# A change to a kernel

A Trainium2 kernel in raw Bass. Each change is traced through the code before it is run; then its result is given, and at the end why.

## The inputs

From the reference program:

~~~python
D_MODEL = 1024
BATCH = 1
SEQ = 512
DEPTH = 2
DEC_BATCH = 8
DEC_SEQ = 16
PAST_LEN = 256
CHUNK = 64
Q_BLOCK = 128
EPS = 1e-6
FOX_HEADS = 6
FOX_DIM = 64
FOX_W = FOX_HEADS * FOX_DIM
DSA_HEADS = 4
DSA_DIM = 64
DSA_W = DSA_HEADS * DSA_DIM
IDX_HEADS = 8
IDX_DIM = 32
TOPK_MAX = 256
MLA_HEADS = 6
MLA_Q_LORA = 256
MLA_KV_LORA = 128
MLA_NOPE = 64
MLA_ROPE = 32
MLA_V = 64
MLA_W = MLA_HEADS * MLA_V
ROPE_THETA = 10000.0
REL_BUCKETS = 32
REL_MAX_DIST = 128
D_FF = -(-8 * D_MODEL // (3 * 256)) * 256
IN_SPLITS = (FOX_W, FOX_W, FOX_W, FOX_HEADS,
             DSA_W, DSA_DIM, DSA_DIM, IDX_HEADS * IDX_DIM, IDX_DIM, IDX_HEADS,
             MLA_Q_LORA, MLA_KV_LORA, MLA_ROPE)
D_IN = sum(IN_SPLITS)
kernel_name = 'hybrid_streaming_encoder_step'
~~~

The reference program's inputs, by name, type and shape:

~~~text
x_prompt: float32 [1, 512, 1024]
x_sample: float32 [8, 16, 1024]
cache_fox_k: float32 [2, 8, 256, 6, 64]
cache_fox_v: float32 [2, 8, 256, 6, 64]
cache_fox_logf: float32 [2, 8, 256, 6]
cache_dsa_k: float32 [2, 8, 256, 64]
cache_dsa_v: float32 [2, 8, 256, 64]
cache_idx_k: float32 [2, 8, 256, 32]
cache_mla_ckv: float32 [2, 8, 256, 128]
cache_mla_kpe: float32 [2, 8, 256, 32]
rel_bias: float32 [32, 4]
norm_mix: float32 [2, 1024]
w_in: float32 [2, 1024, 2254]
fox_gq: float32 [2, 64]
fox_gk: float32 [2, 64]
fox_bf: float32 [2, 6]
dsa_gq: float32 [2, 64]
dsa_gk: float32 [2, 64]
idx_gk: float32 [2, 32]
mla_gqa: float32 [2, 256]
mla_wqb: float32 [2, 256, 576]
mla_gqn: float32 [2, 64]
mla_gqr: float32 [2, 32]
mla_gkv: float32 [2, 128]
mla_gkr: float32 [2, 32]
mla_wkvb: float32 [2, 128, 768]
mla_gkn: float32 [2, 64]
w_fox_out: float32 [2, 384, 1024]
w_dsa_out: float32 [2, 256, 1024]
w_mla_out: float32 [2, 384, 1024]
w_gate: float32 [2, 1024, 3072]
w_o: float32 [2, 1024, 1024]
norm_ffn: float32 [2, 1024]
w_ffn_in: float32 [2, 1024, 5632]
w_ffn_out: float32 [2, 2816, 1024]
~~~

## The kernel

This version passes the check below. Parts that the changes do not touch are left out, as marked.

~~~python
from contextlib import ExitStack
import concourse.bass as bass
from concourse import mybir
F32 = mybir.dt.float32
F32R = mybir.dt.float32r
BF16 = mybir.dt.bfloat16
ALU = mybir.AluOpType
ACT = mybir.ActivationFunctionType
AX = mybir.AxisListType
P = 128
D, DEPTH, SEQ, DECB, DECT, PAST = 1024, 2, 512, 8, 16, 256
FH, DH, MH, IH = 6, 4, 6, 8
HD, IDM, ROPE = 64, 32, 32
QL, KVL = 256, 128
DFF = 2816
TT = (SEQ + DECB * DECT) // P
PT_TILES = SEQ // P
NTOK = TT * P
HALF = NTOK // 2
KD = D // P
# ... lines 21 to 27 left out
GROUPS = [(1158, 384), (1542, 296), (0, 384), (384, 384), (768, 390), (1838, 416)]
FF_GROUPS = [8, 8, 6]
C_IN = 0
C_GATE = C_IN + 4 * len(GROUPS)
# ... lines 32 to 68 left out
for _n, _w in (("ident", P), ("ones", P), ("tri", P), ("btri", P), ("suffix", P), ("fchunk", P), ("fdec", P), ("delta", DECT), ("bsel", DECB), ("cos", TT * ROPE),
# ... lines 70 to 75 left out
for _n, _w in (("eye", P), ("causal", P), ("chunk", P), ("mfox", 240), ("mall", 240), ("rsel", DECB * HD), ("gsel", FH * P), ("fsel", 4 * FH * DECT)):
# ... lines 77 to 88 left out
DSA_ITEMS = [("dsa", h, t) for t in range(PT_TILES) for h in range(DH)] + [("dsas", None, b) for b in range(DECB)]
# ... lines 90 to 148 left out
HOME = {
# ... lines 150 to 155 left out
    "gnorm": 40960, "g1": 40960, "ff_act": 45056, "act": 47616, "kf": 47616, "g3": 48640, "rope_new": 52224,
    "qzm": 52736, "wz": 53760, "ktb0": 53760, "rope_past1": 55040, "ctb1": 57088, "g6": 56320, "p_d": 57856, "mv": 60032, "g7": 64000,
# ... lines 158 to 173 left out
    def __init__(self, sem, per_layer=0, credit=0):
        self.sem, self.per_layer, self.credit = sem, per_layer, credit
    def at(self, layer, n):
        return layer * self.per_layer + (self.credit + n)
def build_program(nc, io):
    ctx = ExitStack()
    with ctx:
        def sig(name, per_layer=0, credit=0):
            return Signal(ctx.enter_context(nc.semaphore(name)), per_layer, credit)
# ... lines 183 to 187 left out
        def place(name, shape, off, dt=F32):
            return nc.alloc_sbuf_tensor_at(name, shape, dt, offset=off)
# ... lines 190 to 201 left out
        def home(name, shape, dt=F32, of=None, off=0):
            at = r_pool + HOME[of or name] + off
            width = 2 if dt == BF16 else 4
            for n in shape[1:]:
                width *= n
            assert at + width <= nc.sbuf_usable_end, name
            return place(name, shape, at, dt)
# ... lines 209 to 223 left out
        gcol = place("gcol", [P, 5], r_gc)
        pen_streams = place("pen_streams", [P, PAST + P], r_pen, BF16)
        ssq = place("ssq", [P, RSLOT, 18], r_ss)
        rsq = place("rsq", [P, RSLOT, 18], r_rs)
        mx = place("mx", [P, 6, 4], r_sm)
        mhalf = place("mhalf", [P, 18], r_sm + 96)
        lnss = place("lnss", [P, 8], r_sm + 192)
        lnr = place("lnr", [P, 8], r_sm + 224)
        w8 = place("w8", [P, DECB], r_w8)
        top8 = place("top8", [P, 8], r_w8 + 32)
        x_sb = home("x_sb", [P, TT, D])
        xn = home("xn", [P, 2, D])
        gnorm = home("gnorm", [P, D])
# ... lines 237 to 242 stand in the diff
        ff_act = home("ff_act", [P, NTOK])
        raw += [home(f"raw{k}", [P, 1024], F32, "rx", 4096 * (k - 2)) for k in (2, 3)]
        h_full = [home(f"h_full{k}", [P, 4, NTOK], F32, "act", KD * NTOK * 4 * k + 4 * NTOK * 4) for k in range(2)]
        th_hi = home("th_hi", [P, 4, 4, HALF], F32R, "th")
        th_lo = home("th_lo", [P, 4, 4, HALF], F32R, "th", 16 * HALF * 4)
        w_sums = home("w_sums", [P, SUMS, 512], F32, "sums")
        part = home("part", [P, 3, HALF], F32, "ub")
        op_hi = [home(f"op_hi{k}", [P, 512], F32R, "sx", 4096 * k) for k in range(3)]
        op_lo = [home(f"op_lo{k}", [P, 512], F32R, "sx", 4096 * k + 2048) for k in range(3)]
        for k in range(2):
            for n, w in ((0, r_w + 8192), (1, r_w + 16384)):
                op_hi.append(place(f"op_hi{3 + 2 * k + n}", [P, 512], w + 4096 * k, F32R))
                op_lo.append(place(f"op_lo{3 + 2 * k + n}", [P, 512], w + 4096 * k + 2048, F32R))
# ... lines 256 to 258 left out
        p_d = home("p_d", [P, TT, 384])
# ... lines 260 to 321 left out
        bias = home("bias", [P, DH, 512])
        biasd = home("biasd", [DH * DECT, 384])
        zd = home("zd", [P, 2, DH * DECT])
# ... lines 325 to 331 left out
            return masks[0:rows, at + a:at + (w if b is None else b)]
        def gn(name):
            at, w = GAIN[name]
            return gains[:, at:at + w]
        def pen_of(t, a, b):
            return pen[:, PEN_AT[t] + a:PEN_AT[t] + b]
        ps = ctx.enter_context(nc.psum_tensor("ps", [P, 8, 512], F32))
        ident = cst("ident")
        STORED = 16 * TT
        chunk_landed = [sig(f"chunk_landed{k}", 16 * LANDED_IN_ALL[k]) for k in range(4)]
        hi_made, lo_made, w_used = sig("hi_made", MADE_IN_ALL), sig("lo_made", MADE_IN_ALL, 2), sig("w_used", MADE_IN_ALL, 2)
        h_copied, h_summed, t_made, th_made, th_split = sig("h_copied", 4), sig("h_summed", 2), sig("t_made", 4), sig("th_made", 4), sig("th_split", 4)
        first_out = sig("first_out", len(FAST))
        sums_made, part_made, silu_half = sig("sums_made", SUMS * len(FAST)), sig("part_made", 5 * len(FAST)), sig("silu_half", len(FAST))
# ... lines 346 to 351 stand in the diff
        ln_sum, ln_root, ln_xn = (sig(n, 2 * TT) for n in ("ln_sum", "ln_root", "ln_xn"))
        ln_tr, ln_hi, ln_lo = (sig(n, 4 * TT) for n in ("ln_tr", "ln_hi", "ln_lo"))
        row_groups = len(GROUPS) + 2 + 2 * len(FF_GROUPS)
        tile_done, proj_out = sig("tile_done", row_groups * (TT - 1)), sig("proj_out", len(GROUPS) * TT)
        x_added = sig("x_added", (2 + 2 * len(FF_GROUPS)) * TT, TT)
        y_done, mix_ready, y_used = sig("y_done", 2 * KD), sig("mix_ready", KD), sig("y_used", 3 * KD)
        g_done, g_moved, g_out = (sig("g_done", GATE_HALVES // 2), sig("g_moved", GATE_HALVES),
                                  [sig(f"g_out{k}", 16 * 3 * GATE_KEPT) for k in range(2)])
        g_in, g_ready, acc_made, mix_half = sig("g_in", 16 * GATE_KEPT), sig("g_ready", KD), sig("acc_made", KD), sig("mix_half", KD)
        at_hi, at_lo, vd_made = sig("at_hi", 1), sig("at_lo", 3), sig("vd_made", 1)
        plain_made, plain_high = sig("plain_made", FF_PLAIN), sig("plain_high", FF_PLAIN)
        silu_ready, act_ready = sig("silu_ready", DFF // P, 2), sig("act_ready", DFF // P, 2)
        sq_sum, sq_root = (sig(n, len(ROOT_WIDTHS)) for n in ("sq_sum", "sq_root"))
        it_scores, it_max, it_exp, it_sum, it_tr, it_pt, it_pv, it_out = (
# ... lines 366 to 381 left out
        pen_ready, bias_in = sig("pen_ready", PT_TILES), sig("bias_in", 16 * 3 * DH)
        store_fox, store_mla, store_dsa = sig("store_fox", 3 * STORED), sig("store_mla", 2 * STORED), sig("store_dsa", 3 * STORED)
        dve_tick, pe_tick, pool_tick, sp_tick = (sig(n) for n in ("dve_tick", "pe_tick", "pool_tick", "sp_tick"))
        def rows_bcast(ap, n):
            return bass.AP(tensor=ap.tensor, offset=ap.offset, ap=[list(ap.ap[0]), [0, n]] + [list(x) for x in ap.ap[1:]])
        def cols_bcast(ap, n):
            return bass.AP(tensor=ap.tensor, offset=ap.offset, ap=[list(x) for x in ap.ap] + [[0, n]])
        def stepped(ap, step, n):
            return bass.AP(tensor=ap.tensor, offset=ap.offset, ap=[list(ap.ap[0]), [step, n], list(ap.ap[-1])])
        def item_shape(i):
            kind, h, t = ALL_ITEMS[i]
            rows = {"foxs": 96, "mlas": 96, "dsas": DH * DECT}.get(kind, P)
# ... lines 394 to 397 left out
        def own_heads(at, b, src, pairs):
            cols = slice(SEQ + DECT * b, SEQ + DECT * b + DECT)
            return [(at[HD * e:HD * e + HD, 0:pairs, cols], stepped(src[HD * e:HD * e + HD, DECT * e:DECT * e + DECT], 2 * DECT, pairs))
                    for e in range(2)]
        SCALE = {"fox": HD ** -0.5, "mla": MD ** -0.5, "dsa": HD ** -0.5}
        y_rows = [io["y_prompt"].rearrange("b (t p) d -> (b t) p d", p=P)[t, :, :] for t in range(PT_TILES)]
        y_rows.append(io["y_sample"].rearrange("b s d -> (b s) d"))
        x_rows = [io["x_prompt"].rearrange("b (t p) d -> (b t) p d", p=P)[t, :, :] for t in range(PT_TILES)]
        x_rows.append(io["x_sample"].rearrange("b s d -> (b s) d"))
        def out_rows(name, layer, t):
            if t < PT_TILES:
                a = io["p_" + name]
                return a[layer, 0, t * P:(t + 1) * P]
# ... lines 411 to 417 stand in the diff
        gate_first = lambda c: raw[raw_slot(c)][:, 0:512]
        gate_second = lambda c: raw[raw_slot(c)][:, 512:1024]
        up_first = lambda c: raw[raw_slot(c + 1)][:, 0:512]
        up_second = lambda c: raw[raw_slot(c + 1)][:, 512:1024]
        T_AT = ((0, 0, 0), (1, 0, HALF), (2, 1, HALF), (3, 1, 0))
        T_COPIED = 3
        FIRST_PARTS = (slice(0, 2 * P), slice(2 * P, NTOK))
        first_bank = lambda q: 2 * q + 6
        bank_base = lambda q, j: first_bank(q) + 4 * (j % 2)
        block = ctx.enter_context(nc.Block())
        def own_wait(eng, tick):
# ... lines 429 to 440 stand in the diff
                    own_wait(sp, sp_tick)
                    sp.dma_start(raw[slot][:, 0:width], io["weights"][layer, c, :, 0:width]).then_inc(chunk_landed[slot].sem, 16)
                def load_gains(layer):
                    sp.dma_start(gains[:, :], io["gains"][layer].partition_broadcast(P)).then_inc(gains_in.sem, 16)
# ... lines 445 to 452 stand in the diff
                def past(name, b):
                    return io["cache_" + name][L, b].rearrange("(j p) n -> p j n", p=P)
                def all_past(name):
                    return io["cache_" + name][L].rearrange("b (j p) n -> p b j n", p=P)
                for c in range(4 if L else 2, C_GATE):
                    chunk(c, c % 2, 2 * GROUPS[c // 4][1])
                    if c == 3 and L == 0:
                        load_gains(0)
                        sp.dma_start(masks_f32[:, :], io["masks"]).then_inc(masks_in.sem, 16)
                    if c == 8:
                        sp.wait_ge(w_used.sem, w_used.at(L, 2))
                        own_wait(sp, sp_tick)
                        sp.dma_start(lf_past[:, :, :, :], io["cache_fox_logf"][L]).then_inc(lf_in.sem, 16)
                    if c == 5:
                        sp.dma_start(wkv[:, :, :].rearrange("p h d -> p (h d)"), io["mla_wkvb"][L]).then_inc(wq_in.sem, 16)
                        sp.dma_start(wqb[:, :, :], io["mla_wqb"][L].rearrange("(k p) n -> p k n", p=P)).then_inc(wq_in.sem, 16)
                    if c == 4:
                        if L == 0:
# ... lines 471 to 474 left out
                            sp.dma_start(io["bias_rows"].rearrange("h p n -> p h n"), bvec[:, :, :]).then_inc(tab_saved.sem, 16)
# ... lines 476 to 479 left out
                        sp.dma_start(iktb[:, :, :], io["cache_idx_kt"][L]).then_inc(iktb_in.sem, 16)
                for c in (C_GATE, C_GATE + 1, C_GATE + 2):
                    chunk(c, c % 2)
                sp.wait_ge(dsa_ready.sem, dsa_ready.at(L, TT))
                own_wait(sp, sp_tick)
                for t in range(TT):
                    sp.dma_start(out_rows("dsa_k", L, t), p_d[:, t, 256:320]).then_inc(store_dsa.sem, 16)
                    sp.dma_start(out_rows("dsa_v", L, t), p_d[:, t, 320:384]).then_inc(store_dsa.sem, 16)
# ... lines 488 to 497 left out
                def gate_store(k):
# ... lines 499 to 501 left out
                    sp.dma_start(io["gates"][m // 3, :, m % 3, half * HALF:(half + 1) * HALF], gst[:, half, :]).then_inc(g_out[half].sem, 16)
                for k in range(GATE_FIRST):
                    gate_store(k)
                    if k == 1:
                        chunk(C_GATE + 3, 1)
                    if k == 4:
                        chunk(C_GATE + 4, 0)
# ... lines 509 to 513 left out
                def fox_keys(b):
                    sp.dma_start(ktb[b % 4][:, :, :], io["cache_fox_kt"][L, b].rearrange("(r p) n -> p r n", p=P)).then_inc(ktb_in[b % 4].sem, 16)
                def latents(b):
                    sp.dma_start(ctb[b % 4][:, :], io["cache_mla_ckvt"][L, b]).then_inc(ctb_in[b % 4].sem, 16)
                def rope_keys(b):
                    sp.dma_start(rope_past[b % 4][:, :], io["cache_mla_kpet"][L, :, b, :]).then_inc(rope_in[b % 4].sem, 16)
                def bias_tables():
                    rows = io["bias_rows"]
                    for h in range(DH):
                        at = lambda off, ap: bass.AP(tensor=rows.tensor, offset=h * P * NTOK + off, ap=ap)
# ... lines 524 to 528 left out
                def gates_back(n):
                    sp.dma_start(graw[n][:, :, :], io["gates"][n]).then_inc(g_in.sem, 16)
                for step in range(N_ITEMS + 2):
                    if step == 0:
                        for k in range(1, GATE_FIRST // 2):
                            chunk(C_GATE + 4 + k, k % 2)
# ... lines 535 to 581 left out
                    if step == 71:
# ... lines 583 to 586 left out
                        sp.dma_start(ktbd[0][:, :, :], io["cache_dsa_kt"][L, :, 0:4, :]).then_inc(ktbd_in[0].sem, 16)
                        sp.dma_start(dv_past[:, :, :, :], all_past("dsa_v")).then_inc(dv_in.sem, 16)
                    if step == 73:
                        sp.wait_ge(tp_out.sem, tp_out.at(L, JOB["mla_streams", 0] + 1))
                        own_wait(sp, sp_tick)
                        sp.dma_start(ktbd[1][:, :, :], io["cache_dsa_kt"][L, :, 4:8, :]).then_inc(ktbd_in[1].sem, 16)
# ... lines 593 to 600 left out
                    for k in GATES_IN[step - 1] if step else ():
# ... lines 602 to 604 left out
                        if half:
                            chunk(C_GATE + 4 + m, m % 2)
                for n in range(KD - 2):
                    chunk(C_OUTS + 4 + n, n % 2)
# ... lines 609 to 618 left out
                sp.dma_start(gnorm[:, :], io["norms"][2 * L + 1].partition_broadcast(P)).then_inc(gnorm_in.sem, 16)
                for c in range(C_O + 2, C_FF):
                    chunk(c, c % 2)
                def ff_chunk(c):
# ... lines 623 to 632 left out
                    sp.dma_start(raw[raw_slot(c)][:, :], io["weights"][L, c]).then_inc(chunk_landed[raw_slot(c)].sem, 16)
                for c in range(C_FF, CHUNKS):
                    ff_chunk(c)
                sp.wait_ge(ln_xn.sem, ln_xn.at(L, 2 * TT))
                own_wait(sp, sp_tick)
                sp.dma_start(gnorm[:, :], io["norms"][2 * L + 2].partition_broadcast(P)).then_inc(gnorm_in.sem, 16)
                if L + 1 < DEPTH:
                    load_gains(L + 1)
                    for c in range(4):
                        chunk(c, c % 2, 2 * GROUPS[0][1], L + 1)
                for t in range(TT):
                    sp.wait_ge(x_added.sem, x_added.at(L, 7 * TT + t + 1))
                    own_wait(sp, sp_tick)
                    sp.dma_start(y_rows[t], x_sb[:, t, :]).then_inc(y_out.sem, 16)
            sp.wait_ge(y_out.sem, 16 * TT * DEPTH)
            sp.wait_ge(gnorm_in.sem, 16 * (2 * DEPTH + 1))
# ... lines 649 to 657 stand in the diff
            pe.wait_ge(ident_in.sem, 16)
            def w_of(c):
                high, low = split_of(c)
                return (high, 0), (high, 1), (low, 0)
            for L in range(DEPTH):
                def norm_transposes(q, t, L=L):
# ... lines 664 to 671 stand in the diff
                            last = pe.transpose(ps[:, norm_bank(q, j), k * P:(k + 1) * P],
                                                xn[:, t % 2, (4 * half + k) * P:(4 * half + k + 1) * P], ident)
                        last.then_inc(ln_tr.sem, 1)
                def row_part(c, width, x_pair, k0, first, last, bank, t):
                    for kk in range(2):
                        for n, (w, x) in enumerate(w_of(c)):
                            mm = pe.matmul(ps[:, bank % 8, 0:width], x_pair[x][:, k0 + kk, t * P:(t + 1) * P],
                                           w[:, kk * width:(kk + 1) * width],
                                           start=first and kk == 0 and n == 0, stop=last and kk == 1 and n == 2)
                    if t == TT - 1:
                        mm.then_inc(w_used.sem, 1)
                    elif last:
                        mm.then_inc(tile_done.sem, 1)
# ... lines 685 to 702 left out
                def gate_half(k):
# ... lines 704 to 708 left out
                    for kk in range(KD):
                        for n, (w, x) in enumerate(w_of(C_GATE + m)):
                            mm = pe.matmul(ps[:, 5, 0:HALF], w[:, kk * P:(kk + 1) * P], h_pair[x][:, kk, half * HALF:(half + 1) * HALF],
                                           start=kk == 0 and n == 0, stop=kk == KD - 1 and n == 2)
                    mm.then_inc((g_done, w_used)[half].sem, 1)
                def column_tile(pair, c, w0, nk, x_pair):
                    for kk in range(nk):
                        for n, (w, x) in enumerate(w_of(c)):
                            for half in range(2):
                                mm = pe.matmul(ps[:, 2 * pair + half, 0:HALF],
                                               w[:, (w0 + kk) * P:(w0 + kk + 1) * P],
                                               x_pair[x][:, kk, half * HALF:(half + 1) * HALF],
                                               start=kk == 0 and n == 0, stop=kk == nk - 1 and n == 2)
                    return mm
                if L == 0:
                    pe.wait_ge(tab_late.sem, 1)
                    norm_transposes(0, 0)
# ... lines 726 to 732 stand in the diff
                    for k in range(2):
# ... lines 734 to 739 stand in the diff
                for c in range(2, C_GATE):
                    g, k = divmod(c, 4)
                    row_chunk(c, GROUPS[g][1], h_pair, 2 * k, k == 0, k == 3, TT * g, lambda t: proj_bank_free(TT * g + t))
                def bank_of(j):
                    if j >= 2:
                        pe.wait_ge(tp_out.sem, tp_out.at(L, j - 1))
                    return 6 + j % 2
                def moved(j):
                    pe.wait_ge(tp_out.sem, tp_out.at(L, j))
                    own_wait(pe, pe_tick)
                def transposes(j, blocks):
                    bank = bank_of(j)
                    own_wait(pe, pe_tick)
# ... lines 753 to 756 left out
                def block(a, n):
                    return bass.AP(tensor=a.tensor, offset=a.offset + n * P, ap=[list(a.ap[0]), [1, P]])
                def pair_scores(i):
# ... lines 760 to 767 left out
                    for e in range(2):
                        r = slice(HD * e, HD * e + HD)
                        mm = pe.matmul(ps[:, (i + e) % 3, 0:width], q[r, t * P:(t + 1) * P], k[r, 0:width], start=True, stop=not masked)
                        if not masked:
                            mm.then_inc(it_scores.sem, 1)
# ... lines 773 to 776 left out
                    if masked:
                        for e in range(2):
                            pe.matmul(ps[:, (i + e) % 3, t * P:width], msk("eye"), msk("causal" if kind == "fox" else "chunk"),
                                      start=False, stop=True).then_inc(it_scores.sem, 1)
                def scores(i):
# ... lines 782 to 793 left out
                    if kind == "mla":
                        pe.matmul(out, qt[:, h, t * P:(t + 1) * P], kt[:, h, 0:width], start=True, stop=False)
                        mm = pe.matmul(ps[:, bank, t * P:width], msk("eye"), msk("chunk"), start=False, stop=True)
                    elif kind in ("foxs", "mlas"):
# ... lines 798 to 819 left out
                        mm = pe.matmul(ps[0:rows, bank, new], msk("eye", 0, rows, rows),
                                       msk("mfox" if kind == "foxs" else "mall", 112 - 16 * t, 240 - 16 * t, rows),
                                       start=False, stop=True)
                    else:
# ... lines 824 to 830 left out
                        mm = pe.matmul(out, msk("rsel", HD * t, HD * (t + 1)), pen_streams[:, :], start=False, stop=True)
                    mm.then_inc(it_scores.sem, 1)
# ... lines 833 to 846 left out
                def pair_values(i):
# ... lines 848 to 854 left out
                    for j in range(blocks):
                        for e in range(2):
                            v = {"fox": lambda: p_v[:, j, HD * (h - 1 + e):HD * (h + e)], "mla": lambda: mv[:, j, h - 1 + e, :],
                                 "dsa": lambda: v_dsa[:, j, :]}[kind]()
                            mm = pe.matmul(ps[HD * e:HD * e + HD, bank, 0:P], v, probs_t[:, (i - 1 + e) % 4, j * P:(j + 1) * P],
                                           start=j == 0, stop=j == blocks - 1)
                    mm.then_inc(it_pv.sem, 2)
                def values(i):
# ... lines 863 to 877 left out
                    for j in range(blocks):
                        first, last = j == 0, j == blocks - 1
                        if kind == "foxs":
                            for pair in range(FH // 2):
                                v = block(vc[s][:, j, :] if j < 2 else p_v[:, TT - 1, :], pair)
                                r = slice(32 * pair, 32 * pair + 32)
                                mm = pe.matmul(ps[r, 4, 0:P], pt[:, j * P + 32 * pair:j * P + 32 * pair + 32], v, start=first, stop=last)
                        if kind == "mlas":
                            c = ckvc[:, t, j, :] if j < 2 else ckv_new[:, :]
                            mm = pe.matmul(ps[0:96, 4, 0:KVL], pt[:, j * P:j * P + 96], c, start=first, stop=last)
                        if kind == "dsas":
                            v = dv_past[:, t, j, :] if j < 2 else v_dsa[:, TT - 1, :]
                            mm = pe.matmul(ps[0:rows, 4, 0:HD], pt[:, j * P:j * P + rows], v, start=first, stop=last)
                    mm.then_inc(it_pv.sem, 1)
                def beside(kind, n):
# ... lines 893 to 904 left out
                    if kind == "mla_expand":
                        moved(JOB["mla_latent", n] + 1)
                        for half in range(2):
                            bank = bank_of(j + half)
                            for k in range(2):
                                mm = pe.matmul(ps[:, bank, 0:288], ct[:, s, k, :], wqb[:, k, 288 * half:288 * half + 288],
                                               start=k == 0, stop=k == 1)
                            mm.then_inc(tp_done.sem, 1)
# ... lines 913 to 928 left out
                    if kind in ("foxs_out", "mlas_out", "dsas_out"):
                        i, rows = {"foxs_out": (I_FOXS, 96), "mlas_out": (I_MLAS, 96), "dsas_out": (I_DSAS, DH * DECT)}[kind]
                        pe.wait_ge(it_out.sem, it_out.at(L, i + n + 1))
                        transposes(j, [av[0:rows, s, :]])
                    if kind == "mla_streams":
                        moved(JOB["mlas_out", DECB - 1] + 1)
                        bank = bank_of(j)
                        for h in range(MH):
                            e, pair = h % 2, h // 2
                            mm = pe.matmul(ps[HD * e:HD * e + HD, bank, pair * P:(pair + 1) * P], wkv[:, h, HD:2 * HD], olt[:, h, :],
                                           start=True, stop=True)
                        mm.then_inc(tp_done.sem, 1)
# ... lines 941 to 951 left out
                pe.wait_ge(proj_out.sem, proj_out.at(L, TT * (len(GROUPS) - 1)))
                pe.wait_ge(dsa_ready.sem, dsa_ready.at(L, TT))
                for t in DSA_ORDER:
                    j = JOB["dsa", t]
                    transposes(j, [p_d[:, t, n * P:(n + 1) * P] for n in range(2)])
                    transposes(j + 1, [block(bkrep[:, t, :, :], 0), p_i[:, t, 0:P], p_i[:, t, P:2 * P], block(ikrep[:, t, :, :], 0)])
                    if t == 0:
                        pe.wait_ge(proj_out.sem, proj_out.at(L, TT * len(GROUPS)))
# ... lines 960 to 962 left out
                for t in range(PT_TILES):
                    terms = [("tri", t)] + [("ones", j) for j in range(t)]
                    for n, (m, j) in enumerate(terms):
                        mm = pe.matmul(ps[0:102, bank, t * P:(t + 1) * P], lfr[:, j, :], cst(m), start=n == 0, stop=n == len(terms) - 1)
                mm.then_inc(tp_done.sem, 1)
# ... lines 968 to 971 left out
                for half in range(2):
                    at = PAST * half
                    pe.matmul(ps[0:120, bank, at:at + P], lf_past[:, half, 0, :], cst("suffix"), start=True, stop=False)
                    pe.matmul(ps[0:120, bank, at:at + P], lf_past[:, half, 1, :], cst("ones"), start=False, stop=True)
                    mm = pe.matmul(ps[0:120, bank, at + P:at + PAST], lf_past[:, half, 1, :], cst("suffix"), start=True, stop=True)
                mm.then_inc(tp_done.sem, 1)
# ... lines 978 to 986 left out
                def index_scores(i):
                    if i == 0:
                        pe.wait_ge(zi_ready.sem, zi_ready.at(L, 1))
                        pe.wait_ge(iktb_in.sem, iktb_in.at(L, 16))
                        pe.wait_ge(proj_out.sem, proj_out.at(L, TT * len(GROUPS)))
# ... lines 992 to 996 left out
                    for j in range(4):
                        r = slice(IDM * j, IDM * j + IDM)
                        mm = pe.matmul(ps[:, j, PAST:PAST + P], zi[r, i, :], xt13[r, 2, SEQ:NTOK], start=False, stop=True)
                    mm.then_inc(ix_done.sem, 4)
                def index_sums(i):
# ... lines 1002 to 1004 left out
                    for j in range(4):
                        r = slice(32 * j, 32 * j + 32)
                        mm = pe.matmul(ps[r, 4, 0:PAST + P], wz[:, 2 * j + i, r], relus[:, j, :], start=i == 0, stop=i == 1)
                    mm.then_inc(ix_dec.sem, 4)
# ... lines 1009 to 1041 left out
                for n in range(KD):
                    c = C_OUTS + n
                    pe.wait_ge(lo_made.sem, lo_made.at(L, c + 1))
                    for j, (w0, k0, nk) in enumerate(BRANCHES):
# ... lines 1046 to 1050 left out
                        mm = column_tile(i % 4, c, w0, nk, (h_hi[:, k0:k0 + nk, :], h_lo[:, k0:k0 + nk, :]))
                        mm.then_inc((y_done, y_done, w_used)[j].sem, 1)
# ... lines 1053 to 1068 left out
                pe.wait_ge(ln_lo.sem, ln_lo.at(L, 2 * TT + 4))
                for part, cols in enumerate(FIRST_PARTS):
                    for u in range(2):
                        if part == 0:
                            pe.wait_ge(lo_made.sem, lo_made.at(L, MADE[C_FF + u]))
                        for kk in range(KD):
                            if part == 0 and kk == 4:
                                norm_transposes(1, 3 + u)
                            for n, (w, x) in enumerate(w_of(C_FF + u)):
                                mm = pe.matmul(ps[:, (6 + 2 * u + part) % 8, 0:cols.stop - cols.start], w[:, kk * P:(kk + 1) * P],
                                               h_pair[x][:, kk, cols], start=kk == 0 and n == 0, stop=kk == KD - 1 and n == 2)
                        if part:
                            mm.then_inc(w_used.sem, 1)
                    pe.wait_ge(ln_lo.sem, ln_lo.at(L, 4 * TT))
# ... lines 1083 to 1089 left out
                def product(c, i, bank, first):
                    pe.wait_ge(lo_made.sem, lo_made.at(L, BASE[c] + i + 1))
                    for kk in range(4):
# ... lines 1093 to 1096 left out
                        mm = pe.matmul(ps[:, bank, 0:HALF], op_lo[i][:, a], x_hi, start=False, stop=kk == 3, skip_group_check=not first)
                    mm.then_inc(w_used.sem, 1)
# ... lines 1099 to 1135 left out
                            pe.wait_ge(x_added.sem, x_added.at(L, added + n - 7))
                    for og in range(2):
                        for k in range(nk // 2):
                            if og == 0 and k == nk // 2 - 1:
                                pe.wait_ge(act_ready.sem, act_ready.at(L, j0))
                                own_wait(pe, pe_tick)
                            if q == len(FF_GROUPS) - 1 and og and k == nk // 2 - 2:
                                last_two(ROWS[q][-2], 512, act_pair, 2 * k, first_bank(q) + TT,
                                         lambda: norm_transposes(0, 0, L + 1) if L + 1 < DEPTH else None)
                                break
                            row_chunk(ROWS[q][nk // 2 * og + k], 512, act_pair, 2 * k, k == 0, k == nk // 2 - 1,
                                      first_bank(q) + TT * og, lambda t: act_bank_free(TT * og + t))
        @block.scalar
        def _(act):
# ... lines 1150 to 1155 stand in the diff
                    if c not in AHEAD:
                        act.wait_ge(w_used.sem, w_used.at(L, c - 3 if c < 4 else c - 1 if c < C_FF else MADE[c - 4]))
                    copy(split_of(c)[0][:, 0:width], raw[raw_slot(c)][:, 0:width]).then_inc(hi_made.sem, 1)
                def norm_hi(q):
                    def mean_square(t):
                        if q + L == 0:
                            act.wait_ge(x0_in[t].sem, 16)
                        else:
                            act.wait_ge(x_added.sem, x_added.at(L, TT + t + 1 if q else t + 1 - TT))
                        if t:
                            act.wait_ge(ln_sum.sem, ln_sum.at(L, TT * q + t))
                        act.activation(x_squares[:, :], x_sb[:, t, :], ACT.Square, scale=D ** -0.5,
                                       accum_out=lnss[:, t:t + 1]).then_inc(ln_sum.sem, 1)
                    ahead = 2 if q + L == 0 else 3
                    for t in range(ahead):
# ... lines 1171 to 1173 left out
                        if t == 0 and q == 0 and L:
                            hi(1, 1, 2 * GROUPS[0][1])
                    if q + L == 0:
# ... lines 1177 to 1180 left out
                        hi(0, 0, 2 * GROUPS[0][1])
                    for j in range(2 * TT):
# ... lines 1183 to 1186 left out
                        if j == 1 and q + L == 0:
                            hi(1, 1, 2 * GROUPS[0][1])
                        if half and t + ahead < TT:
                            mean_square(t + ahead)
                        if q and half and t >= T_COPIED:
                            act.wait_ge(ln_lo.sem, ln_lo.at(L, 2 * TT + j + 1))
# ... lines 1193 to 1195 left out
                if L:
                    hi(0, 0, 2 * GROUPS[0][1])
                norm_hi(0)
                act.wait_ge(y_out.sem, y_out.at(L, 0))
                proj = [lambda t: p_d[:, t, :], lambda t: p_i[:, t, :], lambda t: p_qk[:, t, 0:384],
                        lambda t: p_qk[:, t, 384:768], lambda t: p_v[:, t, :], lambda t: p_m[:, t, :]]
                for g, (_, width) in enumerate(GROUPS):
                    for k in range(4):
                        c = 4 * g + k + 1
                        if c > 1:
                            hi(c, c % 2, 2 * GROUPS[c // 4][1] if c < C_GATE else 1024)
# ... lines 1207 to 1475 left out
                for q, nk in enumerate(FF_GROUPS):
# ... lines 1477 to 1487 left out
                                act.activation(sg[:, jg % 2, 0:HALF], ps[:, bank % 8, 0:HALF], ACT.Silu).then_inc(silu_half.sem, 1)
                            if j + 1 < nk:
                                operand_hi(c + 2, i, BASE[c] + i + 1)
                            elif i == 4:
                                row_hi(ROWS[q][0], BASE[c] + 5)
                        act.wait_ge(part_made.sem, part_made.at(L, 5 * s + 5))
                        act.activation(sg[:, jg % 2, HALF:NTOK], part[:, 0, :], ACT.Silu).then_inc(silu_ready.sem, 1)
                    row_hi(ROWS[q][1], BASE[STEPS[q][-1]] + PRODUCTS)
                    for c in ROWS[q][2:]:
                        row_hi(c, MADE[c - 2])
                    if q + 1 < len(FF_GROUPS):
                        c = STEPS[q + 1][0]
                        for i in range(PRODUCTS):
# ... lines 1501 to 1506 stand in the diff
            pool.wait_ge(const_made.sem, 1)
            for L in range(DEPTH):
                def norm_roots():
                    for t in range(TT):
                        pool.wait_ge(ln_sum.sem, ln_sum.at(L, t + 1))
                        pool.tensor_tensor(lnss[:, t:t + 1], lnss[:, t:t + 1], lnss[:, 7:8], ALU.add)
                        pool.drain()
                        pool.tensor_tensor(lnr[:, t:t + 1], lnss[:, t:t + 1], mhalf[:, 0:1], ALU.pow).then_inc(ln_root.sem, 1)
                norm_roots()
                pool.wait_ge(ln_xn.sem, ln_xn.at(L, TT))
                pool.memset(wz[:, :, :], 0.0)
                pool.drain()
                pool.memset(zi[:, :, :], 0.0).then_inc(fills_made.sem, 1)
# ... lines 1520 to 1524 left out
                for n, width in enumerate(ROOT_WIDTHS):
                    if n == 1:
                        pool.wait_ge(proj_out.sem, proj_out.at(L, TT))
                        pool.tensor_copy(v_dsa[:, :, :], p_d[:, :, 320:384]).then_inc(vd_made.sem, 1)
# ... lines 1529 to 1556 left out
                for half in range(2):
                    k = slice(4 * half, 4 * half + 4)
                    pool.wait_ge(ln_lo.sem, ln_lo.at(L, 2 * TT + half + 1))
# ... lines 1560 to 1565 left out
                        pool.wait_ge(ln_tr.sem, ln_tr.at(L, 4 * TT))
                        pool.wait_ge(w_used.sem, w_used.at(L, MADE[C_FF + 1]))
                    else:
                        pool.wait_ge(lo_made.sem, lo_made.at(L, BASE[FAST[s - 1]] + 4))
                    pool.tensor_tensor(w_sums[:, 0, :], up_first(c), up_second(c), ALU.add).then_inc(sums_made.sem, 1)
                    pool.drain()
                    pool.tensor_tensor(w_sums[:, 1, :], w_sums[:, 0, :], gate_first(c), ALU.subtract).then_inc(sums_made.sem, 1)
                    pool.drain()
                    pool.tensor_tensor(w_sums[:, 2, :], gate_first(c), up_first(c), ALU.subtract).then_inc(sums_made.sem, 1)
                    if s:
                        pool.wait_ge(lo_made.sem, lo_made.at(L, BASE[FAST[s - 1]] + PRODUCTS))
                    pool.tensor_tensor(w_sums[:, 3, :], gate_second(c), w_sums[:, 1, :], ALU.subtract).then_inc(sums_made.sem, 1)
                    pool.drain()
        @block.vector
# ... lines 1580 to 1585 stand in the diff
            last.then_inc(tab_late.sem, 1)
            dve.wait_ge(const_made.sem, 1)
            for L in range(DEPTH):
                def step(ins):
                    dve.drain()
                    return ins
                def lo(c, slot, width=1024):
                    dve.wait_ge(hi_made.sem, hi_made.at(L, c + 1))
                    high, low = split_of(c)
                    dve.tensor_tensor(low[:, 0:width], raw[raw_slot(c)][:, 0:width], high[:, 0:width].bitcast(F32), ALU.subtract).then_inc(lo_made.sem, 1)
                def norm(q, added):
                    def rest(t):
                        for half in range(2):
                            j = 2 * t + half
                            dve.wait_ge(ln_hi.sem, ln_hi.at(L, 2 * TT * q + j + 1))
                            dst = slice(4 * half, 4 * half + 4), slice(t * P, (t + 1) * P)
                            dve.tensor_tensor(h_lo[:, dst[0], dst[1]], ps[:, norm_bank(q, j), :].rearrange("p (k n) -> p k n", k=4),
                                                         h_hi[:, dst[0], dst[1]].bitcast(F32), ALU.subtract).then_inc(ln_lo.sem, 1)
                    def scaled(t):
                        dve.wait_ge(ln_root.sem, ln_root.at(L, TT * q + t + 1))
                        if t >= 2:
                            dve.wait_ge(ln_tr.sem, ln_tr.at(L, 2 * TT * q + 2 * t - 2))
# ... lines 1608 to 1614 stand in the diff
                    elif L:
                        lo(1, 1, 2 * GROUPS[0][1])
                    added(2)
                    scaled(1)
                    if q + L == 0:
                        lo(0, 0, 2 * GROUPS[0][1])
                    rest(0)
                    if q + L == 0:
                        lo(1, 1, 2 * GROUPS[0][1])
                    added(3)
                    scaled(2)
                    rest(1)
                    added(4)
                    scaled(3)
# ... lines 1629 to 1632 left out
                def row_added(L, og, index, c, bank0, t):
# ... lines 1634 to 1637 left out
                    x = x_sb[:, t, bass.ds(og * 512, 512)]
# ... lines 1639 to 1642 left out
                LAST_ROWS = (1, 4 * len(GROUPS) + 8 + 8 * (len(FF_GROUPS) - 1) + 4, ROWS[-1][-1], first_bank(len(FF_GROUPS) - 1) + TT)
# ... lines 1644 to 1646 left out
                if L:
                    lo(0, 0, 2 * GROUPS[0][1])
# ... lines 1649 to 1670 left out
                def dsa_sums(t):
                    if t == 0:
                        dve.wait_ge(proj_out.sem, proj_out.at(L, 2 * TT))
                    mul(sq_a[:, 0:320], p_d[:, t, 0:320], p_d[:, t, 0:320])
# ... lines 1675 to 1678 left out
                def dsa_norm(t):
                    rooted(("dsa", t))
                    q = p_d[:, t, 0:256].rearrange("p (h d) -> p h d", d=HD)
                    mul(q, q, cols_bcast(root_of(("dsa", t), 0, 4), HD))
                    k, ik, iw = p_d[:, t, 256:320], p_i[:, t, 256:288], p_i[:, t, 288:296]
# ... lines 1684 to 1710 left out
                def latent_norm(t):
                    rooted(("latent", t))
                    for n, (a, b, g) in enumerate(LATENT):
                        last = dve.scalar_tensor_tensor(p_m[:, t, a:b], p_m[:, t, a:b], root_of(("latent", t), n, n + 1), gn(g), ALU.mult, ALU.mult)
# ... lines 1715 to 1722 left out
                for c in range(1, C_GATE + 1):
                    if c > 1:
                        lo(c, c % 2, 2 * GROUPS[c // 4][1] if c < C_GATE else 1024)
# ... lines 1726 to 1771 left out
                for whole, piece, rows in pieces:
                    last = dve.tensor_tensor(piece[96:rows, :], whole[96:rows, :], piece[96:rows, :], ALU.subtract)
# ... lines 1774 to 1782 left out
                def maxima(i):
# ... lines 1784 to 1787 left out
                    if kind[0:3] == "dsa":
                        dve.wait_ge(it_tr.sem, it_tr.at(L, i - 2))
                        if i == I_DSA:
                            dve.wait_ge(bias_in.sem, bias_in.at(L, 16 * 3 * DH))
# ... lines 1792 to 1811 left out
                def beside(kind, n):
                    s = n % 2
                    if kind == "index_sum":
# ... lines 1815 to 1820 left out
                        else:
                            last = dve.scalar_tensor_tensor(acc, relu[:, s, 0:w], scale, acc, ALU.mult, ALU.add)
# ... lines 1823 to 1918 left out
                for n in range(KD):
# ... lines 1920 to 1923 left out
                    for j, dst in enumerate((acc, term, term)):
# ... lines 1925 to 1932 left out
                        if j:
                            last = step(dve.tensor_tensor(acc, acc, term, ALU.add))
# ... lines 1935 to 1938 left out
                for og in range(2):
                    for k in range(4):
                        lo(C_O + 4 * og + k + 1, (k + 1) % 2)
                    if og == 0:
                        add_rows(0, 4 * len(GROUPS), C_O + 3, 0)
                norm(1, lambda t: row_added(L, 1, 4 * len(GROUPS) + 4, C_O + 7, TT, t))
                d0 = 4 * len(GROUPS) + 8
# ... lines 1946 to 2056 left out
def shape_constants():
# ... lines 2058 to 2064 left out
    half = ROPE // 2
# ... lines 2066 to 2069 left out
    rsel = (np.arange(P)[:, None, None, None] == DECT * np.arange(DECB)[None, :, None, None] + np.arange(DECT)) & np.ones((1, 1, DH, 1), bool)
    tables = {
        "ident": c == p, "eye": c == p, "ones": np.ones((P, P)), "tri": p <= c, "btri": (p // DECT == c // DECT) & (p <= c),
        "suffix": p > c, "causal": neg(c > p), "chunk": neg((p < 64) & (c >= 64)),
# ... lines 2074 to 2091 left out
def lay_out_weights(i):
# ... lines 2093 to 2103 left out
    rows(0, i["w_in"], GROUPS)
# ... lines 2105 to 2120 left out
OUTPUTS = [("y_prompt", (1, SEQ, D)), ("y_sample", (DECB, DECT, D))] + [
# ... lines 2122 to 2125 left out
def kernel(**inputs):
# ... lines 2127 to 2136 left out
        for at in (0, 64, 96):
            w[..., at:at + 4 * FH] = rows
        return w
    arrays = {
        "x_prompt": i["x_prompt"], "x_sample": i["x_sample"], "consts": consts, "masks": masks, "onehot": np.tile(onehot, (DH, 1)),
        "rel_bias": np.repeat(i["rel_bias"].T.reshape(DH * 32, 1), P, 1),
        "weights": lay_out_weights(i),
        "gains": np.concatenate([i[n] for n in ("mla_gqa", "mla_gkv", "mla_gkr", "mla_gqr", "fox_gk", "dsa_gk", "idx_gk", "fox_bf")], 1),
        "norms": np.concatenate([np.stack([i["norm_mix"], i["norm_ffn"]], 1).reshape(2 * DEPTH, D), np.zeros((1, D), np.float32)]),
# ... lines 2146 to 2156 left out
    io = {n: nc.dram_tensor(f"in_{n}", a.shape, F32, kind="ExternalInput").ap() for n, a in arrays.items()}
    for n, shape in OUTPUTS:
        io[n] = nc.dram_tensor(f"out_{n}", shape, F32, kind="ExternalOutput").ap()
    io["bias_rows"] = nc.dram_tensor("bias_rows", (DH, P, NTOK), F32, kind="Internal").ap()
    io["gates"] = nc.dram_tensor("gates", (KD, P, 3, NTOK), F32, kind="Internal").ap()
    build_program(nc, io)
    r = run_bass_kernel_spmd(nc, [{f"in_{n}": a for n, a in arrays.items()}], core_ids=[0])
    return tuple(r.results[0][f"out_{n}"] for n, _ in OUTPUTS)
~~~

## The check

Each version is built for the chip and then run in the instruction-level simulator with its race detector on. The run must end, and the outputs must be finite and agree with the reference within bounds. A version can fail by a data race, a semaphore race, a deadlock, NaN or inf, wrong values, a read of memory that it has not written, or a refusal by the build. The simulator fills memory that was never written with NaN and refuses most reads of bytes that still belong to an earlier tile.

## Change 1, to the kernel above

~~~diff
--- before.py
+++ after.py
@@ -237,6 +237,7 @@
         x_squares = home("x_squares", [P, D])
         masks_f32 = home("masks_f32", [P, NMASK])
         onehot = home("onehot", [P, NTOK])
+        ones, norm_row = home("ones", [P, P], F32, "p_d"), home("norm_row", [P, D // 4], F32, "p_d", 4 * P)
         relb = home("relb", [P, P])
         bvec = home("bvec", [P, DH, NTOK])
         sg = home("sg", [P, 2, NTOK])
@@ -346,6 +347,7 @@
         ident_in, const_in, tab_in, tab_done, tab_late, tab_early, tab_saved = (
             sig(n) for n in ("ident_in", "const_in", "tab_in", "tab_done", "tab_late", "tab_early", "tab_saved"))
         masks_in, masks_made = sig("masks_in"), sig("masks_made")
+        ones_made, gain_out, gain_moved, gain_copied = (sig(n) for n in ("ones_made", "gain_out", "gain_moved", "gain_copied"))
         x0_in, const_made = [sig(f"x0_in{t}") for t in range(TT)], sig("const_made")
         wq_in, gains_in, gcol_made, fills_made = sig("wq_in", 16 * 2), sig("gains_in", 16 * 2), sig("gcol_made", 1), sig("fills_made", 4)
         gnorm_in, x_in, y_out = sig("gnorm_in", 16 * 2), sig("x_in", 16 * TT), sig("y_out", 16 * TT)
@@ -411,7 +413,7 @@
             a = io["s_" + name]
             return a.rearrange("l b s h d -> l (b s) h d")[layer] if len(a.shape) == 5 else a.rearrange("l b s d -> l (b s) d")[layer]
         def norm_bank(q, j):
-            return 2 + j % 3 if q else 6 + j % 2
+            return (2 if q else 5) + j % 3
         def operand_raw(c, i):
             total, k, a = OPERANDS[i]
             return w_sums[:, total - 1, :] if total else raw[raw_slot(c + k)][:, a:a + 512]
@@ -429,12 +431,14 @@
             eng.sem_inc(tick.sem, 1)
         @block.sync
         def _(sp):
+            row = norm_row[:, :]
+            strips = bass.AP(tensor=row.tensor, offset=row.offset, ap=[[32 * row.ap[0][0], 4], [1, D // 4]])
+            sp.dma_start(strips, io["norms"][0].rearrange("(a n) -> a n", a=4)).then_inc(gnorm_in.sem, 16)
             sp.dma_start(onehot[:, :], io["onehot"]).then_inc(tab_in.sem, 16)
             sp.dma_start(relb[:, :], io["rel_bias"]).then_inc(tab_in.sem, 16)
             sp.dma_start(x_sb[:, 0, :], x_rows[0]).then_inc(x0_in[0].sem, 16)
             sp.dma_start(consts[:, 0:P], io["consts"][:, 0:P]).then_inc(ident_in.sem, 16)
             sp.dma_start(x_sb[:, 1, :], x_rows[1]).then_inc(x0_in[1].sem, 16)
-            sp.dma_start(gnorm[:, :], io["norms"][0].partition_broadcast(P)).then_inc(gnorm_in.sem, 16)
             for L in range(DEPTH):
                 def chunk(c, slot, width=1024, layer=L):
                     sp.wait_ge(lo_made.sem, lo_made.at(layer, c - 1))
@@ -445,8 +449,8 @@
                     sp.dma_start(gcol[:, :], io["gcol"][layer]).then_inc(gains_in.sem, 16)
                 if L == 0:
                     chunk(0, 0, 2 * GROUPS[0][1])
+                    chunk(1, 1, 2 * GROUPS[0][1])
                     sp.dma_start(x_sb[:, 2, :], x_rows[2]).then_inc(x0_in[2].sem, 16)
-                    chunk(1, 1, 2 * GROUPS[0][1])
                     for t in range(3, TT):
                         sp.dma_start(x_sb[:, t, :], x_rows[t]).then_inc(x0_in[t].sem, 16)
                     sp.dma_start(consts[:, P:NCONST], io["consts"][:, P:NCONST]).then_inc(const_in.sem, 16)
@@ -649,9 +653,18 @@
         @block.tensor
         def _(pe):
             pe.sem_inc(w_used.sem, w_used.credit)
+            pe.wait_ge(gnorm_in.sem, 16)
+            pe.wait_ge(ones_made.sem, 1)
+            for k in range(4):
+                mm = pe.matmul(ps[:, 4 + k, 0:D // 4], ones[32 * k:32 * k + 1, :],
+                               norm_row[32 * k:32 * k + 1, :], start=True, stop=True)
+            mm.then_inc(gain_out.sem, 1)
             pe.wait_ge(tab_in.sem, 32)
             for half in range(2):
                 for h in range(DH):
+                    if (half, h) == (0, 2):
+                        pe.wait_ge(gain_moved.sem, 1)
+                        pe.wait_ge(gain_copied.sem, 1)
                     r = slice(32 * h, 32 * h + 32)
                     mm = pe.matmul(ps[:, 2 * h + half, 0:HALF], relb[r, :], onehot[r, half * HALF:(half + 1) * HALF], start=True, stop=True)
             mm.then_inc(tab_done.sem, 1)
@@ -664,8 +677,8 @@
                     pe.wait_ge(ln_xn.sem, ln_xn.at(L, TT * q + t + 1))
                     for half in range(2):
                         j = 2 * t + half
-                        if j >= 3 - (q == 0):
-                            pe.wait_ge(ln_lo.sem, ln_lo.at(L, 2 * TT * q + j - 1 - q))
+                        if j >= 3:
+                            pe.wait_ge(ln_lo.sem, ln_lo.at(L, 2 * TT * q + j - 2))
                         if q and j - 3 >= 2 * T_COPIED:
                             pe.wait_ge(h_copied.sem, h_copied.at(L, j - 2 - 2 * T_COPIED))
                         for k in range(4):
@@ -726,7 +739,6 @@
                 norm_transposes(0, 1)
                 if L == 0:
                     pe.wait_ge(tab_early.sem, 1)
-                    pe.wait_ge(const_in.sem, 16)
                 pe.wait_ge(lo_made.sem, lo_made.at(L, 2))
                 for t in range(TT):
                     pe.wait_ge(ln_lo.sem, ln_lo.at(L, 2 * t + 2))
@@ -734,6 +746,8 @@
                         row_part(k, GROUPS[0][1], h_pair, 2 * k, k == 0, False, t, t)
                     if t + 2 < TT:
                         norm_transposes(0, t + 2)
+                if L == 0:
+                    pe.wait_ge(const_in.sem, 16)
                 def proj_bank_free(n):
                     if n >= 8:
                         pe.wait_ge(proj_out.sem, proj_out.at(L, n - 7))
@@ -1150,6 +1164,8 @@
             def copy(dst, src, scale=1.0):
                 return act.activation(dst, src, ACT.Copy, scale=scale)
             act.sem_inc(silu_ready.sem, silu_ready.credit)
+            act.wait_ge(gain_out.sem, 1)
+            copy(gnorm[:, 0:512].rearrange("p (a b) -> p a b", a=2), ps[:, 4:6, 0:D // 4]).then_inc(gain_moved.sem, 1)
             for L in range(DEPTH):
                 def hi(c, slot, width=1024):
                     act.wait_ge(chunk_landed[raw_slot(c)].sem, chunk_landed[raw_slot(c)].at(L, 16 * LANDED[c]))
@@ -1501,6 +1517,7 @@
                             operand_hi(c, i, MADE[c - 3] if i < 3 else MADE[c - 2] if i < 5 else MADE[c - 1])
         @block.gpsimd
         def _(pool):
+            pool.memset(ones[:, :], 1.0).then_inc(ones_made.sem, 1)
             pool.memset(mhalf[:, :], -0.5)
             pool.drain()
             pool.memset(lnss[:, 7:8], EPS).then_inc(const_made.sem, 1)
@@ -1580,6 +1597,8 @@
         def _(dve):
             for s in (lo_made, act_ready, x_added):
                 dve.sem_inc(s.sem, s.credit)
+            dve.wait_ge(gain_out.sem, 1)
+            dve.tensor_copy(gnorm[:, 512:1024].rearrange("p (a b) -> p a b", a=2), ps[:, 6:8, 0:D // 4]).then_inc(gain_copied.sem, 1)
             dve.wait_ge(tab_done.sem, 1)
             for h in range(DH - 1, 1, -1):
                 last = dve.tensor_copy(bvec[:, h, :].rearrange("p (a b) -> p a b", a=2), ps[:, 2 * h:2 * h + 2, 0:HALF])
@@ -1608,7 +1627,11 @@
                         dve.scalar_tensor_tensor(xn[:, t % 2, :], x_sb[:, t, :], lnr[:, t:t + 1], gnorm[:, :], ALU.mult, ALU.mult).then_inc(ln_xn.sem, 1)
                     added(0)
                     added(1)
-                    dve.wait_ge(gnorm_in.sem, gnorm_in.at(L, 16 * (q + 1)))
+                    if q + L == 0:
+                        dve.wait_ge(gain_moved.sem, 1)
+                        dve.wait_ge(gain_copied.sem, 1)
+                    else:
+                        dve.wait_ge(gnorm_in.sem, gnorm_in.at(L, 16 * (q + 1)))
                     scaled(0)
                     if q:
                         lo(C_FF + 1, 1)
~~~

### Trace

1. The hunks in order.
   - New SBUF views `ones` [128,128] and `norm_row` [128,256], both at the `p_d` home.
   - Four new semaphores.
   - `norm_bank(0, j)` changes from 6,7 to 5,6,7.
   - The first gain DMA changes from a 128-row broadcast into `gnorm` to four strips in `norm_row`, issued first.
   - `chunk(1, ...)` goes before the load of x tile 2.
   - PE gets four broadcast matmuls into banks 4 to 7, and waits before table (0,2).
   - The transpose wait becomes `j >= 3`, `ln_lo` at j-2.
   - PE's `const_in` wait moves behind the first row parts.
   - ACT copies banks 4,5 and DVE banks 6,7 into `gnorm`.
   - Pool fills `ones`.
   - `scaled(0)` waits for both copies when q+L is 0.

2. Strip DMA. `row.ap[0][0]` is one row, so the destination is `[[32 rows, 4], [1, 256]]`: partitions 0, 32, 64, 96, 256 floats each. The source `(a n) -> a n`, a=4, has shape [4,256]. The partition step is in dim 0, which is where the Trainium skill's DMA page says a DMA takes its partitions. Four rows use fewer than 16 engines, but the same page has the sequencer supply the remainder, so 16 means all landed.

3. Bytes. `ones` covers 57856 to 58368 and `norm_row` 58368 to 59392, inside `p_d` (5*384*4 = 7680 bytes, to 65536). Nothing grows. Does another early tensor lie there? `gnorm` is 40960 to 45056, clear. ACT writes `p_d` only in projection, after its own `gain_out` wait, hence after PE's reads. Everything ACT or DVE writes, `bvec` and `x_squares` included, also follows that wait. The homes of `onehot` and `relb`, whose DMAs are unordered with the new writes, are in left-out lines; nothing printed shows an overlap.

4. Broadcast matmuls. Is every operand byte written? PE waits `gnorm_in` 16 and `ones_made` 1. Pool memsets all of `ones`; PE reads only rows 0, 32, 64, 96 of `norm_row`, columns 0:256, all loaded. K=1, M=128, N=256 fp32 is 1 KiB of one bank. The starts 32k are legal row tile positions. The four row tiles write four different banks 4,5,6,7, so the PSUM warning about row tiles in one bank is not met. Each has start=True. `gain_out` is on the fourth, and matmuls complete in program order, so it covers all four.

5. Copies. ACT reads `ps[:, 4:6, 0:256]` into `gnorm[:, 0:512]` viewed [P,2,256]; DVE reads 6:8 into 512:1024. Segment k is in bank 4+k, so order holds. Both start after `gain_out` and use separate banks. PE meanwhile writes table (0,0) to bank 0 and (0,1) to bank 2. Before (0,2), bank 4, it waits for both copies. Later banks 6,1,3,5,7 follow that wait. Closed.

6. Start-up cycle? The strip DMA is SP's first instruction, the `ones` memset Pool's first. PE needs only these two. ACT and DVE increment their credits, then wait on PE. DVE's copy precedes `tab_done`, and PE needs that copy before finishing tables; DVE does it first. No cycle.

7. Gain reader. `scaled(0)` in q=0, L=0 waits `gain_moved` and `gain_copied` before the first use; DVE's wait also orders its own earlier write. For q=1, L=0 the wait is 32: strip 16 plus the `norms[1]` load 16. The final count is 1+2*2 = 5 loads, 80, equal to `16 * (2 * DEPTH + 1)`. PE's wait of 16 precedes every later gain load, because those come after work that needs PE.

8. Norm banks, L=0. Is bank 5 free at j=0? Tables h=2 use banks 4,5 and h=3 banks 6,7. DVE copies h=3, then h=2, and the last copy raises `tab_late`, awaited before `norm_transposes(0, 0)`. So 5,6,7 are free. j=2 goes to bank 7 with no `ln_lo` wait, first use. j=3 returns to bank 5 and waits `ln_lo` 1, DVE's read of j=0; that read waited `ln_hi` 1, so ACT is done too. j=4, bank 6, waits 2. j=9, bank 5, waits 7, the read of j=6. Row parts use banks 0 to 4, disjoint from 5 to 7.

9. Leaving the norm. Projection tile n=5 has no wait in `proj_bank_free`. If it takes bank 5, is j=9 read? PE waited `ln_lo` 2*4+2 = 10 before the fifth row part, so all ten halves were read. Closed.

10. Norm banks, L=1. The last group q=2 has `first_bank` 10: og=0 uses 2,3,4,5,6; og=1 starts at 15, banks 7,0,1,2,3. `norm_transposes(0, 0, L + 1)` now writes 5 and 6 (og=0, tiles 3 and 4). PE first waits `ln_xn` for L=1, produced after `added(0)` and `added(1)`, og=1 row additions that follow the og=0 ones on DVE's in-order queue. j=2 takes bank 7, holding og=1 tile 0, read in `added(0)`. j=3 waits `ln_lo` at 1 for bank 5. For q=1 the old wait was j-1-1 = j-2 from j=3, identical. DVE's reader calls `norm_bank`; ACT's reading line is left out, so nothing more can be said about it.

11. The earlier transpose at j=2 has dropped one `ln_lo` wait. Does `xn` lose cover? DVE rewrites slot t%2 only after `ln_tr` 2t-2, and PE reads only after `ln_xn` t+1. `xn` is safe without the dropped wait.

12. `const_in`. Transposes use `ident`, covered by `ident_in`, whose PE wait remains. Row parts read only weights and `h_pair`. The wait now precedes chunk 2, so every projection output, and every consumer ordered through `proj_out`, still follows it. Only `w_used` 1 and 2 lose that cover; the printed waits on them free raw or split weight buffers.

13. SP reorder. `chunk(1, ...)` waits `lo_made` at credit 2, supplied by DVE's initial `sem_inc`, before DVE waits for anything. x tile 2 still has its own `x0_in[2]`. No cycle.

14. Weighing. No fault appears in the printed lines. The riskiest access is the transpose into bank 5, closed by `tab_late` in L=0, by `ln_lo` at j-2 on reuse and by `ln_xn` in L=1. Remaining doubt is in unprinted homes beside `onehot` and `relb` and in ACT's unprinted read. The forecast is a pass.

Verdict before the run: it passes the check (chance of passing: 86 in 100).

### Result

The version passed the check.

## Why change 1 passed

A near version failed with a data race:

~~~text
PsumBankConflict: PSUM bank conflict (core 0): PE WRITE(ps) and the earlier PE WRITE(ps) both use PSUM bank 6, partitions 0-31, and nothing orders them: the earlier instruction is PE instruction #1 and engine PE is only synchronized with PE instructions through #0. PSUM collision: two Tensor Engine matmuls from different row tiles (stationary operands at SBUF partitions 0 and 32, tiling mode 32x128) write the same PSUM bank quadrant (partitions 0-127 and 0-127) without ordering. The PE array runs different row tiles of one tiling mode concurrently; on trn2 this is NRT error 1004 (PSUM_COLLISION) at 4 or more fp32 columns per matmul and silently wrong sums at 1-2 columns.
[cut]
~~~

From that version to this one:

~~~diff
--- before.py
+++ after.py
@@ -657,5 +657,5 @@
             pe.wait_ge(ones_made.sem, 1)
             for k in range(4):
-                mm = pe.matmul(ps[:, 6 + k // 2, D // 4 * (k % 2):D // 4 * (k % 2) + D // 4], ones[32 * k:32 * k + 1, :],
+                mm = pe.matmul(ps[:, 4 + k, 0:D // 4], ones[32 * k:32 * k + 1, :],
                                norm_row[32 * k:32 * k + 1, :], start=True, stop=True)
             mm.then_inc(gain_out.sem, 1)
@@ -663,5 +663,5 @@
             for half in range(2):
                 for h in range(DH):
-                    if (half, h) == (0, DH - 1):
+                    if (half, h) == (0, 2):
                         pe.wait_ge(gain_moved.sem, 1)
                         pe.wait_ge(gain_copied.sem, 1)
@@ -1166,5 +1166,5 @@
             act.sem_inc(silu_ready.sem, silu_ready.credit)
             act.wait_ge(gain_out.sem, 1)
-            copy(gnorm[:, 0:512], ps[:, 6, :]).then_inc(gain_moved.sem, 1)
+            copy(gnorm[:, 0:512].rearrange("p (a b) -> p a b", a=2), ps[:, 4:6, 0:D // 4]).then_inc(gain_moved.sem, 1)
             for L in range(DEPTH):
                 def hi(c, slot, width=1024):
@@ -1599,5 +1599,5 @@
                 dve.sem_inc(s.sem, s.credit)
             dve.wait_ge(gain_out.sem, 1)
-            dve.tensor_copy(gnorm[:, 512:1024], ps[:, 7, :]).then_inc(gain_copied.sem, 1)
+            dve.tensor_copy(gnorm[:, 512:1024].rearrange("p (a b) -> p a b", a=2), ps[:, 6:8, 0:D // 4]).then_inc(gain_copied.sem, 1)
             dve.wait_ge(tab_done.sem, 1)
             for h in range(DH - 1, 1, -1):
~~~

The tightest place is the four gain matmuls. Their operands start at partitions 0, 32, 64 and 96, so they are four row tiles that the PE array may run at once. By the Trainium skill's PSUM page, row tiles of one tiling mode must not write one bank quadrant together; different columns do not help.

The near version wrote `ps[:, 6 + k // 2, ...]`: k=0 and k=1 both in bank 6, k=2 and k=3 both in bank 7. The message names PE instruction #1 as the earlier write, says PE is synchronized with its own instructions only through #0, and gives stationary operands at partitions 0 and 32 and bank 6. Its columns 0:256 and 256:512 were disjoint, and it was still refused. `ps[:, 4 + k, 0:D // 4]` gives one bank each, 4 to 7.

The table matmuls, also row tiles, reuse those banks: (0,2) puts row tile 64 in bank 4, where the gain matmul k=0 used row tile 0. The moved test `(half, h) == (0, 2)` makes PE wait for `gain_moved` and `gain_copied` first. Both follow `gain_out`, on the last gain matmul, and matmuls complete in program order. Tables (0,0) and (0,1) use banks 0 and 2. The ACT and DVE copies read `4:6` and `6:8`, so they share no bank. The new bank with the old wait position was not run.

On a chip. No chip run of this version is shown, and a pass in the simulator leaves that open.

The trace in hindsight. The forecast was right. Step 4 decided it: four row tiles, four banks; step 5 closed the reuse of banks 4 to 7 by the tables.

Step 12 is false in one statement. "Only w_used 1 and 2 lose that cover": `norm_transposes(0, t + 2)` for t = 0, 1, 2 also stood behind the old `const_in` wait, so `ln_tr` 5 to 10 lose it too.

Steps 3 and 10 left open unprinted homes and ACT's bank read; the pass settles both for the simulator. Step 14 ranked bank 5 transposes as riskiest; the near run failed at the gain matmuls.

To carry over. When small-K matmuls start at different 32-partition offsets, check that row tiles of one tiling mode in flight together do not write one PSUM bank quadrant, disjoint columns being no protection, and that a wait or an explicit drain orders the next row tile of that mode that reuses it.
